# A change to a kernel

A Trainium2 kernel in Tile. Each change is traced through the code before it is run; then its result is given, and at the end why.

## The inputs

From the reference program:

~~~python
D_MODEL = 2048
BATCH = 1
SEQ = 256
DEPTH = 1
ATTN_WIDTH = D_MODEL // 2
CONV_WIDTH = D_MODEL - ATTN_WIDTH
HEAD_DIM = 128
N_HEADS = ATTN_WIDTH // HEAD_DIM
IN_COLS = 3 * ATTN_WIDTH + 2 * CONV_WIDTH
BLOCK = 256
TOP_BLOCKS = 3
Q_CHUNK = 16
CONV_K = 31
N_BUCKETS = 32
MAX_DISTANCE = 128
N_GROUPS = 4
EXPERTS_PER_GROUP = 8
N_EXPERTS = N_GROUPS * EXPERTS_PER_GROUP
EXPERT_TOP_K = 2
D_EXPERT = 256
PLE_DIM = 256
ALPHA = (2 * DEPTH) ** 0.25
BETA = (8 * DEPTH) ** -0.25
LN_EPS = 1e-5
kernel_name = "hymba_moba_conformer_hmoe_deepnorm"
_drawn_inputs = setup_inputs
def setup_inputs(seed: int = 0) -> dict:
    key = jax.random.key(seed)
    ks = jax.random.split(key, 24)
    f32 = jnp.float32
    nrm = lambda k, shape, s: jax.random.normal(k, shape, f32) * s
    return {
        "x": nrm(ks[0], (BATCH, SEQ, D_MODEL), 1.0),
        "p": nrm(ks[1], (DEPTH, BATCH, SEQ, PLE_DIM), 1.0),
        "w_in": nrm(ks[2], (DEPTH, D_MODEL, IN_COLS), D_MODEL ** -0.5),
        "conv_w": nrm(ks[3], (DEPTH, CONV_K, CONV_WIDTH), CONV_K ** -0.5),
        "conv_b": nrm(ks[4], (DEPTH, CONV_WIDTH), 0.02),
        "conv_ln_g": 1.0 + nrm(ks[5], (DEPTH, CONV_WIDTH), 0.02),
        "conv_ln_b": nrm(ks[6], (DEPTH, CONV_WIDTH), 0.02),
        "w_out": nrm(ks[7], (DEPTH, ATTN_WIDTH + CONV_WIDTH, D_MODEL), BETA * D_MODEL ** -0.5),
        "rel_bias": nrm(ks[8], (N_BUCKETS, N_HEADS), 0.5),
        "ln1_g": 1.0 + nrm(ks[9], (DEPTH, D_MODEL), 0.02),
        "ln1_b": nrm(ks[10], (DEPTH, D_MODEL), 0.02),
        "router_g_w": nrm(ks[11], (DEPTH, D_MODEL, N_GROUPS), D_MODEL ** -0.5),
        "router_g_b": nrm(ks[12], (DEPTH, N_GROUPS), 0.01),
        "router_e_w": nrm(ks[13], (DEPTH, D_MODEL, N_EXPERTS), D_MODEL ** -0.5),
        "router_e_b": nrm(ks[14], (DEPTH, N_EXPERTS), 0.01),
        "expert_w_gu": nrm(ks[15], (DEPTH, N_EXPERTS, D_MODEL, 2 * D_EXPERT), D_MODEL ** -0.5),
        "expert_w_down": nrm(ks[16], (DEPTH, N_EXPERTS, D_EXPERT, D_MODEL), BETA * D_EXPERT ** -0.5),
        "ln2_g": 1.0 + nrm(ks[17], (DEPTH, D_MODEL), 0.02),
        "ln2_b": nrm(ks[18], (DEPTH, D_MODEL), 0.02),
        "ple_w": nrm(ks[19], (DEPTH, PLE_DIM, D_MODEL), 0.5 * PLE_DIM ** -0.5),
        "ple_gate_w": nrm(ks[20], (DEPTH, D_MODEL, D_MODEL), D_MODEL ** -0.5),
    }
def setup_inputs(seed=0):
    import zlib
    import numpy as np
    out = dict(_drawn_inputs(seed))
    spreads = {}
    factors = {'conv_b': 3.532,
     'conv_ln_g': 6.003,
     'conv_ln_b': 5.896,
     'router_g_b': 6.491,
     'router_e_b': 5.383,
     'ln2_g': 2.909,
     'ln2_b': 2.928}
    for name, (base, spread) in spreads.items():
        noise = np.random.default_rng([zlib.crc32(name.encode()), seed]).standard_normal(out[name].shape)
        drawn = base * np.exp(spread * noise) if base else spread * noise
        out[name] = __import__('jax').numpy.asarray(drawn.astype(out[name].dtype))
    for name, factor in factors.items():
        out[name] = (out[name] * factor).astype(out[name].dtype)
    return out
~~~

## The kernel

This version passes the check below. Parts that the changes do not touch are left out, as marked.

~~~python
from contextlib import ExitStack, contextmanager
from itertools import product
import numpy as np
import concourse.bass as bass
import concourse.tile as tile
from concourse import mybir
from concourse._compat import with_exitstack
F32 = mybir.dt.float32
F32R = mybir.dt.float32r
I32 = mybir.dt.int32
AF = mybir.ActivationFunctionType
ALU = mybir.AluOpType
AX = mybir.AxisListType
SP = mybir.EngineType.SP
P = 128
T = 256
NT = 2
D = 2048
KT = D // P
NH = 8
CT = 8
CONV_K = 31
NE = 32
EPG = 8
NG = 4
CH = 512
NCH = D // CH
NB = 32
EPS = 1e-5
ALPHA = 2.0 ** 0.25
SCALE = P ** -0.5
RING = 7
RESIDENT = 0
AHEAD = 0
PAIRS = (((15, 32), (3, 128), "resident"), ((7, 64), (9, 64), 0), ((19, 32), (4, 128), 1),
         ((11, 64), (13, 64), None), ((23, 32), (5, 128), 2), ((27, 32), (6, 128), None))
W1 = 5
AFF_LATE = 300
WOUT = ((0, (0, 1)), (1, (0, 1)), (2, (0, 1)), (0, (2, 3)), (1, (2, 3)), (2, (2, 3)), (3, (0, 1, 2, 3)))
TAPS = 1.6
STEPS = 2.5
XS = 1
DENSE_EVERY = 4
FIRST_EVERY = 2
GS = (2, 2)
XTB = 8
TMB = 3
OSB = 4
WARM = (0, 20)
SCB = 3
UB = 6
PTB = 1
WSB = 3
def _t5_bucket(n):
    n = np.maximum(n, 0)
    me = NB // 2
    nf = np.maximum(n, me).astype(np.float32)
    large = me + (np.log(nf / np.float32(me)) / np.log(128 / me) * (NB - me)).astype(np.int32)
    large = np.minimum(large, NB - 1)
    return np.where(n < me, n, large)
def _constants():
    cols, where = [], {}
    def put(name, a):
        full = np.zeros((P, a.shape[1]), np.float32)
        full[: a.shape[0]] = a
        where[name] = (sum(c.shape[1] for c in cols), a.shape[1])
        cols.append(full)
    p = np.arange(P)
    put("ident", np.eye(P))
    put("ones", np.ones((P, P)))
    put("tri", (p[:, None] < p[None, :]).astype(np.float32))
    put("st64", (p[:, None] % 64 == np.arange(64)[None]).astype(np.float32))
    put("st32", (p[:, None] % 32 == np.arange(32)[None]).astype(np.float32))
    put("iota1", np.tile(1 + np.arange(P), (P, 1)))
    put("descg", np.tile(NG - np.arange(NG), (P, 1)))
    put("desce", np.tile(NE - np.arange(NE), (P, 1)))
    e = np.arange(NE)
    put("desce1", np.tile(NE - e + 64, (P, 1)))
    put("kmul", np.full((P, NE), NE))
    put("kneg", np.full((P, NE), -NE))
    last = (e == RESIDENT).astype(np.float32) * 1e5
    put("kdiff", (e + last)[:, None] - (e + last)[None])
    put("iota0", np.tile(e, (NE, 1)))
    put("ecol", e[:, None])
# ... lines 85 to 90 left out
    put("bucket", oh)
    return np.concatenate(cols, 1).astype(np.float32), where
_CONST, _CW = _constants()
_CE = _CW["avg"][0]
_SMALLS = (("convw", CT * CONV_K), ("convb", CT), ("clng", CT), ("clnb", CT), ("relb", NH),
           ("rw", KT * 36), ("rb", 36), ("g1c", KT), ("b1c", KT), ("g2c", KT), ("b2c", KT), ("pT", 2 * T))
_SW, _o = {}, 0
for _n, _s in _SMALLS:
    _SW[_n] = (_o, _s)
    _o += _s
_SN = _o
_SE = _SW["rw"][0]
_RN = _SW["pT"][0] - _SE
@with_exitstack
def tile_trunk(ctx, tc, xT, x, smalls, consts, win_m, win_v, wout, lnrows,
               gu, dn, plew, wgate, out):
    nc = tc.nc
    PE, ACT, DVE, POOL = nc.tensor, nc.scalar, nc.vector, nc.gpsimd
    @contextmanager
    def later(off):
        p = tc.cur_priority
        tc.cur_priority = p + off
        yield
        tc.cur_priority = p
    base = ctx.enter_context(tc.tile_pool(name="base", bufs=1))
    ringp = ctx.enter_context(tc.tile_pool(name="ring", bufs=RING))
    ps = ctx.enter_context(tc.tile_pool(name="ps", bufs=1, space=bass.MemoryType.PSUM))
    dram = ctx.enter_context(tc.tile_pool(name="dram", bufs=1, space=bass.MemoryType.DRAM))
    wsp = ctx.enter_context(tc.tile_pool(name="ws", bufs=WSB))
    rp = ctx.enter_context(tc.tile_pool(name="rp", bufs=1, side="right"))
    NC1 = _CE
    cst = base.tile([P, NC1], F32, name="cst")
    z = [base.tile([P, D], F32, name=f"z{t}") for t in range(NT)]
    epsc = base.tile([P, 1], F32, name="epsc")
    DVE.memset(epsc, EPS)
    stA, stB, stS, stH = (ExitStack() for _ in range(4))
    mp = ctx.enter_context(tc.tile_pool(name="mp", bufs=1, side="right"))
    ap = stA.enter_context(tc.tile_pool(name="ap", bufs=1))
    cst2 = ap.tile([P, _CONST.shape[1] - NC1], F32, name="cst2")
    sml = ap.tile([P, _SE], F32, name="sml")
    def C(name):
        o, n = _CW[name]
        return cst[:, o:o + n] if o < NC1 else cst2[:, o - NC1:o - NC1 + n]
    def S_(name):
        o, n = _SW[name]
        return sml[:, o:o + n]
    def pst(shape, name, tag):
        return ps.tile(shape, F32, tag=tag, bufs={"g": 4, "d": 2, "x": 2}[tag], name=name)
    def load(src, name, into=None):
        t = into or ringp.tile([P, D], F32, tag="ring", name=name)
        nc.sync.dma_start(t, src)
        return t
    def split(src, h, l):
        ACT.copy(h, src)
        return DVE.tensor_tensor(l, src, h.bitcast(F32), op=ALU.subtract)
    taps = []
    due, turn = [0.0], [0]
    rate = [TAPS]
    def step():
        turn[0] = 1 - turn[0]
        i = turn[0] if len(taps) > 1 else 0
        if next(taps[i], taps) is taps:
            taps.pop(i)
    def fill(ins):
        due[0] = min(due[0] + rate[0], 4 * rate[0]) if taps else 0.0
        with tc.issue_after(ins.ins):
            while taps and due[0] >= 1.0:
                due[0] -= 1.0
                step()
    def wsplit(src, name, parts=None):
        h, l = parts or (wsp.tile([P, CH], F32R, tag=f"w{i}", name=f"{name}{i}") for i in "hl")
        fill(split(src, h, l))
        return h, l
    @contextmanager
    def in_order():
# ... lines 166 to 170 left out
        for i in traced[start:]:
            if i.engine in (PE.engine, ACT.engine, DVE.engine):
                if i.engine in prev:
                    tc.add_manual_dep(
# ... lines 175 to 178 left out
    def tok(t):
        return slice(t * P, (t + 1) * P)
    def mm_tok(outs, xh_, xl_, wh, wl, first, last):
        for t, o in enumerate(outs):
            PE.matmul(o, xh_(t), wh, start=first, stop=False)
            PE.matmul(o, xl_(t), wh, start=False, stop=False)
        for t, o in enumerate(outs):
            PE.matmul(o, xh_(t), wl, start=False, stop=last)
    def mm_last(outs, xh_, xl_, items):
        for t, o in enumerate(outs):
            for i, (kt, wh, wl) in enumerate(items):
                PE.matmul(o, xh_(kt, t), wh, start=False, stop=False)
                PE.matmul(o, xl_(kt, t), wh, start=False, stop=False)
                PE.matmul(o, xh_(kt, t), wl, start=False, stop=i == len(items) - 1)
    def warm(n, name):
        if n:
            o = pst([P, CH], f"warm{name}", "x")
            for _ in range(n):
                PE.matmul(o[:, :P], C("ident"), C("ident"), start=True, stop=True)
# ... lines 198 to 210 left out
    wa0 = ringp.tile([P, D], F32, tag="ring", name="wa0")
    wg0 = ringp.tile([P, D], F32, tag="ring", name="wg0")
    xstage = [ringp.tile([P, D], F32, tag="ring", name=f"xT{i}") for i in range(2)]
# ... lines 214 to 218 left out
    xh = [ap.tile([P, 8, T], F32R, name=f"xh{i}") for i in range(2)]
    xl = [ap.tile([P, 8, T], F32R, name=f"xl{i}") for i in range(2)]
    def x_split(q):
        i = q // 2
        for k in range(q % 2 * 4, q % 2 * 4 + 4, XS):
            ks = slice(k, k + XS)
            split(xstage[i].rearrange("p (k t) -> p k t", k=8)[:, ks], xh[i][:, ks], xl[i][:, ks])
    def X(kt):
        return xh[kt // 8][:, kt % 8], xl[kt // 8][:, kt % 8]
    def halves(name):
        return [[mp.tile([P, 2, T], F32R, tag=f"{i}{p}", name=f"{name}{i}{p}") for p in range(KT // 2)] for i in "hl"]
    mixes = halves("mix")
    mixh, mixl = ([m[i // 2][:, i % 2] for i in range(KT)] for m in mixes)
    def quarter(o, w, hf, name, before=None):
        wh, wl = wsplit(w[:, hf * CH:(hf + 1) * CH], f"ws{name}{hf}")
        if before:
            before(hf)
        for k in range(4):
            kt = hf * 4 + k
            a, b = X(kt)
            PE.matmul(o, wh[:, k * P:(k + 1) * P], a, start=kt == 0, stop=False)
            PE.matmul(o, wh[:, k * P:(k + 1) * P], b, start=False, stop=False)
        for k in range(4):
            kt = hf * 4 + k
            PE.matmul(o, wl[:, k * P:(k + 1) * P], X(kt)[0], start=False, stop=kt == KT - 1)
    def projT(m, name, between=(), w=None):
        w = w or load(win_m[m], f"w{name}")
        o = pst([P, CH], f"p{name}", "g")[:, :T]
        for hf in range(4):
            quarter(o, w, hf, name)
            if hf < len(between):
                between[hf]()
        return o
    biasn = ap.tile([P, NH, T], F32, name="biasn")
    def position_bias():
        relm = ap.tile([NB + 1, NH], F32, name="relm")
# ... lines 255 to 258 left out
        wsb = ap.tile([NH, 384], F32, name="wsb")
        ACT.copy(wsb, wps[:NH, :384])
        wdr = dram.tile([NH, P, 384], F32, name="wdr")
# ... lines 262 to 266 left out
    yall = ap.tile([P, CT, T], F32, tag="yall", name="yall")
    cw = S_("convw").rearrange("p (c k) -> p c k", c=CT)
    ysum = ap.tile([P, T], F32, name="ysum")
    def running(total, each, c):
        if c == 1:
            yield DVE.tensor_tensor(total, each[0], each[1], op=ALU.add)
        elif c > 1:
            yield DVE.tensor_tensor(total, total, each[c], op=ALU.add)
    for c in range(CT):
# ... lines 276 to 285 left out
        u = ap.tile([P, ypad + T], F32, tag="u", bufs=UB, name=f"u{c}")
        sg = ap.tile([P, T], F32, tag="sg", bufs=2, name=f"sg{c}")
# ... lines 288 to 292 left out
        def convolve(c, u, y):
            for k in range(1, CONV_K):
                yield DVE.scalar_tensor_tensor(y, u[:, k:k + T], cw[:, c, k:k + 1], y, op0=ALU.mult, op1=ALU.add)
            yield from running(ysum, [yall[:, i] for i in range(CT)], c)
# ... lines 297 to 302 left out
    v = [ap.tile([P, NH * P], F32, name=f"v{t}") for t in range(NT)]
    for c in range(2):
        o = [pst([P, CH], f"pv{c}{t}", "g") for t in range(NT)]
        for g in range(4):
            w = load(win_v[c, g], f"wv{c}{g}")
            for k in range(4):
                kt = g * 4 + k
                wh, wl = wsplit(w[:, k * CH:(k + 1) * CH], f"wsv{c}{kt}")
                a, b = X(kt)
                mm_tok(o, lambda t: a[:, tok(t)], lambda t: b[:, tok(t)], wh, wl, kt == 0, kt == KT - 1)
        for t in range(NT):
            ACT.copy(v[t][:, c * CH:(c + 1) * CH], o[t])
    def conv_norm():
        mean = pst([P, CH], "cmean", "x")[:, :T]
        PE.matmul(mean, C("avg"), ysum, start=True, stop=True)
        sq = [ap.tile([P, ypad + T], F32, tag="u", bufs=UB, name=f"sq{c}")[:, :T] for c in range(CT)]
# ... lines 319 to 324 left out
        crs = ap.tile([P, T], F32, name="crs")
        ctmp = ap.tile([P, T], F32, name="ctmp")
        with tc.issue_after(last_exp[0].ins):
            rstd_of(cvar, crs, ctmp, None)
        yield
        for c in range(CT):
            yield DVE.tensor_tensor(yall[:, c], yall[:, c], crs, op=ALU.mult)
            cs = ap.tile([P, T], F32, tag="sg", bufs=2, name=f"cs{c}")
            with tc.issue_after(last_exp[0].ins):
                last_swish[:] = [
                    ACT.activation(cs, yall[:, c], AF.Silu, bias=S_("clnb")[:, c:c + 1], scale=S_("clng")[:, c:c + 1])]
            yield split(cs, mixh[NH + c], mixl[NH + c])
    last_exp = []
    class Head:
        def __init__(self, h):
            self.h = h
        def scores(self):
# ... lines 342 to 345 left out
            pr = ap.tile([P, 3 * P], F32, tag="pr", bufs=2, name=f"pr{h}")
            DVE.scalar_tensor_tensor(pr[:, 0:P], s[:, 0:P], SCALE, biasn[:, h, P:T], op0=ALU.mult, op1=ALU.add)
            DVE.scalar_tensor_tensor(pr[:, P:], s[:, P:P + T], SCALE, biasn[:, h], op0=ALU.mult, op1=ALU.add)
            nm = ap.tile([P, 2], F32, tag="nm", bufs=2, name=f"nm{h}")
            DVE.tensor_reduce(nm[:, 0:1], pr[:, 0:P], axis=AX.X, op=ALU.max, negate=True)
            DVE.tensor_reduce(nm[:, 1:2], pr[:, P:], axis=AX.X, op=ALU.max, negate=True)
            sm = ap.tile([P, 2], F32, tag="sm", bufs=2, name=f"sm{h}")
            ACT.activation(pr[:, 0:P], pr[:, 0:P], AF.Exp, bias=nm[:, 0:1], accum_out=sm[:, 0:1])
# ... lines 354 to 358 left out
        def turn(self):
            h = self.h
            tp = pst([P, CH], f"tp{h}", "x")
            for i in range(3):
                PE.transpose(tp[:, i * P:(i + 1) * P], self.pr[:, i * P:(i + 1) * P], C("ident"))
            self.pt = ap.tile([P, 3 * P], F32, tag="pt", bufs=PTB, name=f"pt{h}")
            ACT.copy(self.pt, tp[:, :3 * P])
        def values(self):
            h = self.h
            av = pst([P, CH], f"av{h}", "d")[:, :T]
            hs = slice(h * P, (h + 1) * P)
            PE.matmul(av, v[0][:, hs], self.pt[:, 0:T], start=True, stop=False)
            PE.matmul(av[:, P:], v[1][:, hs], self.pt[:, T:], start=False, stop=True)
            split(av, mixh[h], mixl[h])
    prev = None
    for h in range(NH):
# ... lines 375 to 380 left out
        hd.kT = ap.tile([P, T], F32, tag="kT", bufs=2, name=f"kT{h}")
        ACT.copy(hd.kT, pk)
        pq = projT(h, f"q{h}", between=(prev.values,) if prev else ())
        hd.qT = ap.tile([P, T], F32, tag="qT", bufs=2, name=f"qT{h}")
# ... lines 385 to 390 left out
    def after(first, then):
        for g in first:
            yield from g
        yield from then
    taps[:] = [after(list(taps), conv_norm())]
    rate[0] = STEPS
    def drain():
        while taps:
            step()
    dum = rp.tile([P, 1], F32, name="dum")
    def stats(zt, st, c):
        DVE.bn_stats(st[:, c], zt[:, c * CH:(c + 1) * CH])
    def R_(name):
        o, n = _SW[name]
        return rw[:, o - _SE:o - _SE + n]
    def router_setup():
        nc.sync.dma_start(rw, smalls[:, _SE:_SE + _RN])
        for i, rows in enumerate((lng, lnb)):
            for c in range(NCH):
                nc.sync.dma_start(rows[c], lnrows[i:i + 1, c * CH:(c + 1) * CH].to_broadcast([P, CH]))
                scaled = ACT.mul(rows[c], rows[c], ALPHA)
        with tc.issue_after(scaled.ins):
            ACT.activation(dum, epsc, AF.Sqrt)
        rw3 = R_("rw").rearrange("p (k n) -> p k n", k=KT)
        gW = rw3
        bW = sp.tile([P, NT, 2, 192], F32, tag="S", bufs=1, name="bW")
        bW = bW.rearrange("p a b c -> p (a b c)")[:, :KT * 36].rearrange("p (k n) -> p k n", k=KT)
        DVE.tensor_tensor(bW, rw3, R_("b1c").unsqueeze(2).to_broadcast([P, KT, 36]), op=ALU.mult)
        DVE.tensor_tensor(gW, rw3, R_("g1c").unsqueeze(2).to_broadcast([P, KT, 36]), op=ALU.mult)
        gbs = bp.tile([P, 2, 36], F32, name="gbs")
        DVE.tensor_reduce(gbs[:, 0], gW.rearrange("p k n -> p n k"), axis=AX.X, op=ALU.add)
# ... lines 422 to 426 left out
        gb = bp.tile([P, 2, 36], F32, name="gb")
        ACT.copy(gb, gbp)
        return gW, gb
    outs, kept, held = {}, [], []
    for c, gs in WOUT:
        if c not in outs:
            outs[c] = [pst([P, CH], f"po{c}{t}", "d" if c == 2 else "g") for t in range(NT)]
        for g in gs:
# ... lines 435 to 437 left out
            for k in range(4):
                kt = g * 4 + k
                wh, wl = wsplit(w[:, k * CH:(k + 1) * CH], f"wso{c}{kt}")
                if c == 3 and kt >= KT - WSB:
                    held.append((kt, wh, wl))
                else:
                    mm_tok(outs[c], lambda t: mixh[kt][:, tok(t)], lambda t: mixl[kt][:, tok(t)], wh, wl,
                           kt == 0, kt == KT - 1)
        if held:
            mm_last(outs[c], lambda kt, t: mixh[kt][:, tok(t)], lambda kt, t: mixl[kt][:, tok(t)], held)
        if gs[-1] < 3:
            continue
        if c == 0:
            stA.close()
            sp = stS.enter_context(tc.tile_pool(name="sp", bufs=1))
            bp = stB.enter_context(tc.tile_pool(name="bp", bufs=1))
            rw = bp.tile([P, _RN], F32, name="rw")
            lng = [sp.tile([P, CH], F32, tag="Yh", bufs=4, name=f"lng{c}") for c in range(NCH)]
            lnb = [sp.tile([P, CH], F32, tag="Yl", bufs=4, name=f"lnb{c}") for c in range(NCH)]
            st1 = [bp.tile([P, NCH, 6], F32, name=f"st1{t}") for t in range(NT)]
            gW, gb = router_setup()
            hhp = stH.enter_context(tc.tile_pool(name="hhp", bufs=1, side="right"))
# ... lines 460 to 463 left out
        zT = [sp.tile([P, 2, T], F32, tag="XT", bufs=XTB, name=f"zT{c}{j}") for j in range(2)]
# ... lines 465 to 475 left out
        for t, (c, zT), k in product(range(NT), kept, range(4)):
            kt = c * 4 + k
            PE.matmul(lgp[t], zT[k // 2][:, k % 2, tok(t)], gW[:, kt], start=kt == 0, stop=kt == KT - 1)
        kept = []
    def norm_stats(sts, pool, name):
        mv = pool.tile([P, NT, 2], F32, name=f"mv{name}")
        for t in range(NT):
            DVE.bn_aggr(mv[:, t], sts[t])
        r = pool.tile([P, NT], F32, name=f"r{name}")
        tmp = pool.tile([P, NT], F32, name=f"rt{name}")
        rstd_of(mv[:, :, 1], r, tmp, NT)
        nmr = pool.tile([P, NT], F32, name=f"nmr{name}")
        DVE.scalar_tensor_tensor(nmr, mv[:, :, 0], -1.0, r, op0=ALU.mult, op1=ALU.mult)
        return [(mv[:, t, 0:1], r[:, t:t + 1], nmr[:, t:t + 1]) for t in range(NT)]
    hTh, hTl = halves("hT")
    gbc = rp.tile([P, 4, KT], F32, name="gbc")
    for i, n in enumerate(("g1c", "b1c", "g2c", "b2c")):
        DVE.tensor_copy(gbc[:, i], R_(n))
    def hT(a, kt):
        return lambda t: a[kt // 2][:, kt % 2, tok(t)]
    def first_norm(c):
        cs = slice(c * CH, (c + 1) * CH)
        for t in range(NT):
            ACT.activation(z[t][:, cs], z[t][:, cs], AF.Identity, bias=mvr[t][2], scale=mvr[t][1])
    def turned(c, norm):
        tps_ = []
        for j in range(2):
            tp = pst([P, 2, T], f"tr{norm}{c}{j}", "x")
            for k in range(2):
                kt = c * 4 + j * 2 + k
                for t in range(NT):
                    PE.transpose(tp[:, k, t * P:(t + 1) * P], z[t][:, kt * P:(kt + 1) * P], C("ident"))
            tps_.append(tp)
        return tps_
    def hidden(c, tps_, pool, tag, bufs, norm):
        tmps = []
        for j, tp in enumerate(tps_):
            tmp = pool.tile([P, 2, T], F32, tag=tag, bufs=bufs, name=f"tm{norm}{c}{j}")
            for k in range(2):
                kt = c * 4 + j * 2 + k
                g_, b_ = (gbc[:, 2 * norm + i, kt:kt + 1] for i in range(2))
                if j:
                    DVE.tensor_scalar(tmp[:, k], tp[:, k], g_, b_, op0=ALU.mult, op1=ALU.add)
                else:
                    ACT.activation(tmp[:, k], tp[:, k], AF.Identity, bias=b_, scale=g_)
            tmps.append(tmp)
        yield
        for j, tmp in enumerate(tmps):
            kt = c * 4 + j * 2
            split(tmp, hTh[kt // 2], hTl[kt // 2])
    hz = []
    def first_split(c):
        hz.append(hhp.tile([P, 2, NT, CH], F32R, tag="hh", bufs=4, name=f"hz{c}"))
        for t in range(NT):
            split(z[t][:, c * CH:(c + 1) * CH], hz[c][:, 0, t], hz[c][:, 1, t])
    def first_affine(c):
        cs = slice(c * CH, (c + 1) * CH)
        for t in range(NT):
            DVE.tensor_tensor(z[t][:, cs], z[t][:, cs], lng[c], op=ALU.mult)
            DVE.tensor_tensor(z[t][:, cs], z[t][:, cs], lnb[c], op=ALU.add)
    order = rp.tile([1, NE], I32, name="order")
    comb = rp.tile([P, NT, NE], F32, name="comb")
    def sources(src):
        kind, i = src
        if kind == "static":
            gs = [gu[i, g] for g in range(4)]
            ds_ = [dn[i, k] for k in range(2)]
        else:
            e = nc.values_load(order[0:1, i:i + 1], engines=[SP], min_val=0, max_val=NE - 1,
                               skip_runtime_bounds_check_because="an expert's index from a permutation")
            gs = [gu[bass.ds(e, 1), g].rearrange("o p f -> (o p) f") for g in range(4)]
            ds_ = [dn[bass.ds(e, 1), k].rearrange("o p f -> (o p) f") for k in range(2)]
        return f"{kind[0]}{i}", gs, ds_
    def down_at(k, n):
        o = k * 1024 + n % 2 * CH
        return slice(o, o + CH)
    last_silu = []
    def activate(nat, w, name):
        at = rp.tile([P, T], F32, tag="at", bufs=2, name=f"at{name}")
        last_silu[:] = [ACT.activation(at, nat[:, :T], AF.Silu)]
        DVE.scalar_tensor_tensor(at, at, w, nat[:, T:], op0=ALU.mult, op1=ALU.mult)
        return at
    class Dense:
        def __init__(self, src, cw_):
            self.cw_ = cw_
            self.name, self.gs, self.ds_ = sources(src)
            self.gp, self.ws = {}, {}
            self.at = 0
        def fetch(self, g, into=None):
            self.gp[g] = load(self.gs[g], f"gu{self.name}{g}", into)
        def fetch_down(self):
            self.dp = [load(self.ds_[k], f"dn{self.name}{k}") for k in range(2)]
        def prep(self, kt, parts=None):
            if kt // 4 not in self.gp:
                self.fetch(kt // 4)
            k = kt % 4
            self.ws[kt] = wsplit(self.gp[kt // 4][:, k * CH:(k + 1) * CH], f"wsg{self.name}{kt}", parts)
        def prep_high(self, kt):
            h, l = (wsp.tile([P, CH], F32R, tag=f"w{i}", name=f"wsg{self.name}{kt}{i}") for i in "hl")
            ACT.copy(h, self.gp[kt // 4][:, kt % 4 * CH:(kt % 4 + 1) * CH])
            self.ws[kt] = h, l
        def prep_low(self, kt):
            h, l = self.ws[kt]
            DVE.tensor_tensor(l, self.gp[kt // 4][:, kt % 4 * CH:(kt % 4 + 1) * CH], h.bitcast(F32), op=ALU.subtract)
        def mm(self, kt):
            if kt == 0:
                self.F = [pst([P, CH], f"F{self.name}_{t}", "g") for t in range(NT)]
            wh, wl = self.ws.pop(kt)
            mm_tok(self.F, hT(hTh, kt), hT(hTl, kt), wh, wl,
                   kt == 0, kt == KT - 1)
            self.at = kt + 1
        def first_half(self):
            while self.at < KT:
                kt = self.at
                if kt not in self.ws:
                    self.prep(kt)
                self.mm(kt)
                if self.at % 4 == 0:
                    yield
        def steps(self):
            yield from self.first_half()
            yield from self.down()
        def down(self):
            name = self.name
            ah = rp.tile([P, 2, T], F32R, tag="dah", name=f"dah{name}")
            al = rp.tile([P, 2, T], F32R, tag="dal", name=f"dal{name}")
            for t in range(NT):
                at = activate(self.F[t], self.cw_(t), f"{name}{t}")
                tp = pst([P, 2, P], f"dtp{name}{t}", "x")
                for k in range(2):
                    PE.transpose(tp[:, k], at[:, k * P:(k + 1) * P], C("ident"))
                split(tp, ah[:, :, t * P:(t + 1) * P], al[:, :, t * P:(t + 1) * P])
            if not hasattr(self, "dp"):
                self.fetch_down()
            dp = self.dp
            for n in range(NCH):
                cs = slice(n * CH, (n + 1) * CH)
                o = [pst([P, CH], f"do{name}{n}{t}", "g") for t in range(NT)]
                for k in range(2):
                    wh, wl = wsplit(dp[n // 2][:, down_at(k, n)], f"wsd{name}{n}{k}")
                    mm_tok(o, lambda t: ah[:, k, tok(t)], lambda t: al[:, k, tok(t)], wh, wl, k == 0, k == 1)
                for t in range(NT):
                    DVE.tensor_tensor(z[t][:, cs], z[t][:, cs], o[t], op=ALU.add)
                if n == 1:
                    yield
            yield
    resident = Dense(("static", RESIDENT), lambda t: comb[:, t, RESIDENT:RESIDENT + 1])
    for g in range(4):
        resident.fetch(g, hhp.tile([P, D], F32, tag="hh", bufs=4, name=f"pre{g}"))
    resident.prep(0, [bp.tile([P, CH], F32R, name=f"early{i}") for i in "hl"])
    if AHEAD:
        resident.fetch_down()
    def rt(name, n):
        return bp.tile([P, NT, n], F32, name=name)
    lg = rt("lg", 36)
    perm = bp.tile([NE, NE], F32, name="perm")
    sc = rp.tile([P, 2, NT, NE], F32, name="sc")
    poss = sc[:, 0]
    combs = sc[:, 1]
    def selection():
        G_ = lg[:, :, 0:NG]
        E_ = lg[:, :, NG:]
# ... lines 638 to 642 left out
        gm, gq, gmq, gmask = rt("gm", 1), rt("gq", NG), rt("gmq", 1), rt("gmask", NG)
        DVE.tensor_reduce(gm, G_, axis=AX.X, op=ALU.max)
        ngm = rt("ngm", 1)
        DVE.tensor_scalar(ngm, gm, -1.0, None, op0=ALU.mult)
        for t in range(NT):
            DVE.scalar_tensor_tensor(gq[:, t], G_[:, t], gm[:, t], C("descg"), op0=ALU.is_equal, op1=ALU.mult)
        DVE.tensor_reduce(gmq, gq, axis=AX.X, op=ALU.max)
        for t in range(NT):
            DVE.tensor_scalar(gmask[:, t], gq[:, t], gmq[:, t], -1e30, op0=ALU.is_lt, op1=ALU.mult)
# ... lines 652 to 657 left out
        for t in range(NT):
            DVE.max(mx[:, t], el[:, t])
        for t in range(NT):
            DVE.scalar_tensor_tensor(ka[:, t], el[:, t], mx[:, t, 0:1], C("desce1"), op0=ALU.is_equal, op1=ALU.mult)
            DVE.scalar_tensor_tensor(kb[:, t], el[:, t], mx[:, t, 1:2], C("desce"), op0=ALU.is_equal, op1=ALU.mult)
        DVE.tensor_tensor(ka, ka, kb, op=ALU.add)
        for t in range(NT):
            DVE.max(kx[:, t], ka[:, t])
        for t in range(NT):
            DVE.tensor_scalar(Aas[:, t], ka[:, t], kx[:, t, 1:2], None, op0=ALU.is_ge)
        pg_, rr, gd = rt("pg_", 1), rt("rr", 1), rt("gd", NG)
        def exponentials():
            for t in range(NT):
                ACT.activation(gd[:, t], G_[:, t], AF.Exp, bias=ngm[:, t], accum_out=pg_[:, t])
            for t in range(NT):
                ACT.activation(rr[:, t], mx[:, t, 0:1], AF.Exp, bias=mx[:, t, 1:2], scale=-1.0)
        picked.extend((exponentials, pg_, rr, ka, kx, Aas))
        yield
        D_ = pst([P, CH], "cnt", "d")[:NE, :NE]
# ... lines 677 to 682 left out
        kgt = bp.tile([NE, NE], F32, name="kgt")
        DVE.tensor_scalar(kgt, D_, 0.0, None, op0=ALU.is_gt)
        rank = bp.tile([NE, 1], F32, name="rank")
# ... lines 686 to 691 left out
    def places(pg_, rr, ka, kx, Aas):
        den, c1, c2 = (rt(n, 1) for n in ("den", "c1", "c2"))
        pm, cmb2 = rt("pm", NE), rt("cmb2", NE)
        pos = pst([P, NT, NE], "pos", "x")
        PE.matmul(pos[:, 0], C("tri"), Aas[:, 0], start=True, stop=True)
        PE.matmul(pos[:, 1], C("ones"), Aas[:, 0], start=True, stop=False)
        PE.matmul(pos[:, 1], C("tri"), Aas[:, 1], start=False, stop=True)
        DVE.scalar_tensor_tensor(den, rr, 1.0, pg_, op0=ALU.add, op1=ALU.mult)
        DVE.reciprocal(c1, den)
        DVE.tensor_tensor(c2, c1, rr, op=ALU.mult)
        DVE.scalar_tensor_tensor(pm, pos, 1.0, Aas, op0=ALU.add, op1=ALU.mult)
        for t in range(NT):
            DVE.tensor_scalar(comb[:, t], ka[:, t], kx[:, t, 0:1], c1[:, t], op0=ALU.is_equal, op1=ALU.mult)
            DVE.tensor_scalar(cmb2[:, t], ka[:, t], kx[:, t, 1:2], c2[:, t], op0=ALU.is_equal, op1=ALU.mult)
        DVE.tensor_tensor(comb, comb, cmb2, op=ALU.add)
        yield
        tps = pst([P, CH], "tps", "d")
        for t in range(NT):
            PE.transpose(tps[:NE, t * P:(t + 1) * P], pm[:, t], C("ident"))
            PE.transpose(tps[:NE, T + t * P:T + (t + 1) * P], comb[:, t], C("ident"))
        yield
        tsb = bp.tile([NE, 2 * T], F32, name="tsb")
        ACT.copy(tsb, tps[:NE])
        yield
        srt = pst([P, 2, NT, NE], "srt", "d")
        for i in range(2):
            for t in range(NT):
                PE.matmul(srt[:, i, t], tsb[:, i * T + t * P:i * T + (t + 1) * P], perm, start=True, stop=True)
        DVE.tensor_copy(sc, srt)
        yield
    def gather_steps(blocks, name, info, XT):
        S = sp.tile([P, NT, 2, 192], F32R, tag="S", bufs=1, name=f"S{name}")
        for b, (r0, M) in enumerate(blocks):
            G = P // M
            W = P + 64 if G == 4 else P
            io = C("iota1")[:, :M].unsqueeze(1).to_broadcast([P, G, M])
            Sw = sp.tile([P, NT, P], F32, tag="Sw", name=f"Sw{name}{b}")
            for t in range(NT):
                DVE.tensor_tensor(
                    S[:, t, b, :P].rearrange("p (g m) -> p g m", g=G), io,
                    poss[:, t, r0:r0 + G].unsqueeze(2).to_broadcast([P, G, M]), op=ALU.is_equal)
                if G == 4:
                    DVE.tensor_copy(S[:, t, b, P:W], S[:, t, b, :W - P].bitcast(F32))
                DVE.tensor_tensor(
                    Sw[:, t].rearrange("p (g m) -> p g m", g=G),
                    S[:, t, b, :P].bitcast(F32).rearrange("p (g m) -> p g m", g=G),
                    combs[:, t, r0:r0 + G].unsqueeze(2).to_broadcast([P, G, M]), op=ALU.mult)
            wp = pst([P, 2], f"wp{name}{b}", "x")
            for t in range(NT):
                PE.matmul(wp[:, 0:1], Sw[:, t], C("ones")[:, 0:1], start=t == 0, stop=t == 1)
            w = sp.tile([P, 1], F32, tag="w", bufs=4, name=f"w{name}{b}")
            ACT.copy(w, wp[:, 0:1])
            info.append((r0, M, w, S, f"{name}{b}"))
        yield
        for q in range(8):
            xp = pst([P, 2, T], f"xp{name}{q}", "x")
            for k in range(2):
                kt = q * 2 + k
                i = 0
                o_ = kt % 4 * P
                for t in range(NT):
                    for part in range(2):
                        PE.matmul(xp[:, k].rearrange("p (b s) -> p b s", b=2), hz[kt // 4][:, part, t, o_:o_ + P],
                                  S[:, t, :, :P], start=i == 0, stop=i == 3)
                        i += 1
            xs = sp.tile([P, 2, T], F32, tag="XT", bufs=XTB, name=f"XT{name}{q}")
            kt = 2 * q
            ACT.activation(xs[:, 0], xp[:, 0], AF.Identity, bias=gbc[:, 1, kt:kt + 1], scale=gbc[:, 0, kt:kt + 1])
            kt += 1
            DVE.tensor_scalar(xs[:, 1], xp[:, 1], gbc[:, 0, kt:kt + 1], gbc[:, 1, kt:kt + 1],
                              op0=ALU.mult, op1=ALU.add)
            XT.append(xs)
            yield
    def normed_half(c, j):
        cs = slice(c * CH + j * 256, c * CH + (j + 1) * 256)
        for t in range(NT):
            ACT.activation(z[t][:, cs], z[t][:, cs], AF.Identity, bias=mvr[t][2], scale=mvr[t][1])
    def turn_half(c, j):
        tp = pst([P, 2, T], f"tr0{c}{j}", "x")
        for k, t in product(range(2), range(NT)):
            kt = c * 4 + j * 2 + k
            PE.transpose(tp[:, k, tok(t)], z[t][:, kt * P:(kt + 1) * P], C("ident"))
        return tp
    def scaled_half(c, j, tp, eng):
        tmp = sp.tile([P, 2, T], F32, tag="XT", bufs=XTB, name=f"tm0{c}{j}")
        for k in range(2):
            kt = c * 4 + j * 2 + k
            g_, b_ = (gbc[:, i, kt:kt + 1] for i in range(2))
            if eng[k] == "v":
                DVE.tensor_scalar(tmp[:, k], tp[:, k], g_, b_, op0=ALU.mult, op1=ALU.add)
            else:
                ACT.activation(tmp[:, k], tp[:, k], AF.Identity, bias=b_, scale=g_)
        return tmp
    def high_half(c, j, tmp):
        ACT.copy(hTh[2 * c + j], tmp)
    def low_half(c, j, tmp):
        DVE.tensor_tensor(hTl[2 * c + j], tmp, hTh[2 * c + j].bitcast(F32), op=ALU.subtract)
    picked = []
    with in_order():
        resident.prep_high(1)
        mvr = norm_stats(st1, bp, "n1")
        warm(W1, "r1")
        sel = selection()
        normed_half(0, 0)
        tp0 = turn_half(0, 0)
        normed_half(0, 1)
        tp1 = turn_half(0, 1)
        tm0 = scaled_half(0, 0, tp0, "aa")
        high_half(0, 0, tm0)
        next(sel)
        exponentials, *picked = picked
        exponentials()
        next(sel)
        low_half(0, 0, tm0)
        resident.mm(0)
        tm1 = scaled_half(0, 1, tp1, "aa")
        high_half(0, 1, tm1)
        next(sel)
        resident.prep_low(1)
        resident.mm(1)
        pl_ = places(*picked)
        next(pl_)
        low_half(0, 1, tm1)
        first_norm(1)
        next(pl_)
        next(pl_)
        resident.prep(2)
        next(pl_)
        first = [], []
        gs_ = gather_steps(PAIRS[0][:2], "p0", *first)
        next(gs_)
        tpn = {}
        for kt in range(2, KT + 2):
            c, k = kt // 4, kt % 4
            if kt < KT:
                if kt + 1 < KT:
                    resident.prep(kt + 1)
                resident.mm(kt)
            if k == 0 and c:
                next(gs_)
            if kt in (2, 4):
                first_norm(2 + c)
            if k == 1 and c:
                next(gs_)
            if k == 2 and c + 1 < NCH:
                tps_ = [turn_half(c + 1, j) for j in range(2)]
                tms_ = [scaled_half(c + 1, j, tps_[j], "av") for j in range(2)]
                for j in range(2):
                    high_half(c + 1, j, tms_[j])
                    low_half(c + 1, j, tms_[j])
            if k == 2 and c < NCH:
                first_split(c)
    stB.close()
    stC = ExitStack()
    cp = stC.enter_context(tc.tile_pool(name="cp", bufs=1))
    def settled():
        for c in range(NCH):
            first_affine(c)
            if c % 2:
                yield
        yield from resident.down()
    sums = {}
    def block(info, XT, b, before_down=None, done=None):
        r0, M, w, S, name = info
        G = P // M
        st = {128: None, 64: "st64", 32: "st32"}[M]
        srcs = [sources(("rank", r0 + e)) for e in range(G)]
        folds = []
        for e in range(G):
            _, gs, _ = srcs[e]
            s0 = b * P + e * M
            pg = pst([P, CH], f"pg{name}{e}", "g")
            for g in range(4):
                gp = load(gs[g], f"gu{name}{e}{g}")
                for k in range(4):
                    kt = g * 4 + k
                    j = kt % G
                    PE.matmul(pg[j * M:(j + 1) * M], XT[kt // 2][:, kt % 2, s0:s0 + M],
                              gp[:, k * CH:(k + 1) * CH],
                              start=kt < G, stop=kt >= KT - G, tile_position=(0, j * M) if G > 1 else None)
                yield
            if G > 1:
                pgs = cp.tile([P, CH], F32, tag="pgs", bufs=4, name=f"pgs{name}{e}")
                ACT.copy(pgs, pg)
                folds.append(pgs)
        if G > 1:
            nat = pst([P, CH], f"nat{name}", "g")
            for e in range(G):
                PE.matmul(nat[e * M:(e + 1) * M], C(st), folds[e], start=True, stop=True,
                          tile_position=(0, e * M))
        else:
            nat = pg
        at = activate(nat, w, name)
        tp = pst([P, 2, P], f"atp{name}", "x")
        for k in range(2):
            PE.transpose(tp[:, k], at[:, k * P:(k + 1) * P], C("ident"))
        aT = cp.tile([P, 2, P], F32, tag="aT", bufs=2, name=f"aT{name}")
        DVE.tensor_copy(aT, tp)
        tabs = []
        for n in range(2 if G == 4 else 1):
# ... lines 892 to 894 left out
            sct = cp.tile([P, T], F32R, tag="sct", bufs=SCB, name=f"sct{name}{n}")
# ... lines 896 to 900 left out
        for hf in range(2):
# ... lines 902 to 908 left out
            Yh = {n: sp.tile([P, CH], F32R, tag="Yh", bufs=4, name=f"Yh{name}{n}") for n in ns}
            Yl = {n: sp.tile([P, CH], F32R, tag="Yl", bufs=4, name=f"Yl{name}{n}") for n in ns}
            for e0 in range(0, G, two):
# ... lines 912 to 914 left out
                for e in es:
                    src = srcs[e][2][hf]
                    if final:
                        dp[e] = ringp.tile([P, D], F32, tag="ring", name=f"dn{name}{e}{hf}")
# ... lines 919 to 933 left out
            if closing:
                with in_order():
                    for n in ns:
                        split(dps[n], Yh[n], Yl[n])
                        sct = tabs[n % 2 if G == 4 else 0]
                        for t in range(NT):
# ... lines 940 to 944 left out
                    warm(WARM[1], "n2")
                return
            for n in ns:
                split(dps[n], Yh[n], Yl[n])
            for n in ns:
                for t in range(NT):
                    o = pst([P, CH], f"so{name}{n}{t}", "x")
                    ts_ = slice(t * P, (t + 1) * P)
                    sct = tabs[n % 2 if G == 4 else 0]
                    with tc.issue_after(mmi.ins):
                        PE.matmul(o, sct[:, ts_], Yh[n], start=True, stop=False)
                        PE.matmul(o, sct[:, ts_], Yl[n], start=False, stop=True)
# ... lines 957 to 960 left out
    st2 = [rp.tile([P, NCH, 6], F32, name=f"st2{t}") for t in range(NT)]
    def done(t, c):
        stats(z[t], st2[t], c)
    def dense(side):
        if side == "resident":
            return settled()
        return Dense(("rank", side), lambda t: combs[:, t, side:side + 1]).steps()
    ple = []
    def embedding(pool):
        pT = pool.tile([P, 2, T], F32, name="pT")
        o_ = _SW["pT"][0]
        nc.sync.dma_start(pT, smalls[:, o_:o_ + 2 * T].rearrange("p (k t) -> p k t", k=2))
        pw = [load(plew[k], f"pw{k}") for k in range(2)]
        ple.extend(pool.tile([P, D], F32, name=f"ple{t}") for t in range(NT))
        yield
        for c in range(NCH):
            cs = slice(c * CH, (c + 1) * CH)
            for t in range(NT):
                pl = pst([P, CH], f"pl{c}{t}", "g")
                for k in range(2):
                    PE.matmul(pl, pT[:, k, t * P:(t + 1) * P], pw[k][:, cs], start=k == 0, stop=k == 1)
                ACT.copy(ple[t][:, cs], pl)
            yield
    nxt, coming = [first], [iter(())]
    for i, (b0, b1, side) in enumerate(PAIRS):
        info, XT = nxt[0]
        def ahead():
            if i + 1 < len(PAIRS):
                info, XT = [], []
                nxt[0] = info, XT
                coming[0] = gather_steps(PAIRS[i + 1][:2], f"p{i + 1}", info, XT)
        def gathering(n):
            for _ in range(n):
                next(coming[0], None)
        last = done if i == len(PAIRS) - 1 else None
        if last:
            stH.close()
            gp_ = ctx.enter_context(tc.tile_pool(name="gp", bufs=1, side="right"))
            sd = embedding(gp_)
        s0 = block(info[0], XT, 0, ahead if b0[1] == 32 else None, last if b0[1] == 32 else None)
        s1 = block(info[1], XT, 1, None if b0[1] == 32 else ahead, None if b0[1] == 32 else last)
        if not last:
            sd = dense(side) if side is not None else iter(())
        if b0[1] == 32:
            every = FIRST_EVERY if side == "resident" else DENSE_EVERY
            m = 0
            for n in range(16):
                next(s0)
                m += 1
                for _ in range((n + 1) * 6 // 16 - n * 6 // 16):
                    next(s1)
                    m += 1
                if m >= every:
                    m -= every
                    next(sd, None)
            for _ in s1:
                pass
            for _ in s0:
                gathering(GS[0])
                m += 1
                if m >= every:
                    m -= every
                    next(sd, None)
        else:
            n = 0
            for st_ in (s0, s1):
                for _ in st_:
                    gathering(GS[1])
                    n += 1
                    if n % 4 == 2:
                        next(sd, None)
        for _ in sd:
            pass
        gathering(9)
    stC.close()
    stS.close()
    dp_ = ctx.enter_context(tc.tile_pool(name="dp", bufs=1))
    wgp = {g: load(wgate[0, g], f"wg0{g}") for g in (2, 3, 0, 1)}
    g2 = gp_.tile([P, D], F32, name="g2")
    b2 = dp_.tile([P, D], F32, name="b2")
    nc.sync.dma_start(g2, lnrows[2:3].to_broadcast([P, D]))
    nc.sync.dma_start(b2, lnrows[3:4].to_broadcast([P, D]))
    gates = {}
    def normed(p):
        ps_, n, o_ = slice(p * 256, (p + 1) * 256), p // 2, p % 2 * 256
        src = [sums[t, n][:, o_:o_ + 256] if (t, n) in sums else z[t][:, ps_] for t in range(NT)]
        ACT.activation(z[0][:, ps_], src[0], AF.Identity, bias=mvr[0][2], scale=mvr[0][1])
        DVE.tensor_scalar(z[1][:, ps_], src[1], mvr[1][0], mvr[1][1], op0=ALU.subtract, op1=ALU.mult)
    def turned2(p):
        tp = pst([P, 2, T], f"trH{p}", "x")
        for k, t in product(range(2), range(NT)):
            kt = 2 * p + k
            PE.transpose(tp[:, k, tok(t)], z[t][:, kt * P:(kt + 1) * P], C("ident"))
        return tp
    def hidden2(p, i, tp):
        tmp = dp_.tile([P, 2, T], F32, tag="tmH", bufs=TMB, name=f"tmH{p}")
        for k in range(2):
            kt = 2 * p + k
            g_, b_ = (gbc[:, 2 + j, kt:kt + 1] for j in range(2))
            if i % 2:
                DVE.tensor_scalar(tmp[:, k], tp[:, k], g_, b_, op0=ALU.mult, op1=ALU.add)
            else:
                ACT.activation(tmp[:, k], tp[:, k], AF.Identity, bias=b_, scale=g_)
        split(tmp, hTh[p], hTl[p])
    def gate_high(kt):
        h, l = (wsp.tile([P, CH], F32R, tag=f"w{i}", name=f"wse0{kt}{i}") for i in "hl")
        ACT.copy(h, wgp[kt // 4][:, kt % 4 * CH:(kt % 4 + 1) * CH])
        gates[kt] = h, l
    def gate_prep(kt):
        if kt not in gates:
            gate_high(kt)
        h, l = gates[kt]
        DVE.tensor_tensor(l, wgp[kt // 4][:, kt % 4 * CH:(kt % 4 + 1) * CH], h.bitcast(F32), op=ALU.subtract)
    def gate_mm(kt):
        wh, wl = gates.pop(kt)
        mm_tok(o, hT(hTh, kt), hT(hTl, kt), wh, wl, kt == order2[0], kt == order2[-1])
    with tc.issue_after(last_silu[0].ins):
        ACT.activation(dum, epsc, AF.Sqrt)
    o = [pst([P, CH], f"pe0{t}", "d") for t in range(NT)]
    pairs = (4, 5, 6, 7, 0, 1, 2, 3)
    order2 = [2 * p + k for p in pairs for k in range(2)]
    NP = len(pairs)
    with in_order():
        for kt in order2[:3]:
# ... lines 1085 to 1089 left out
        gate_prep(kt0)
        tps_ = []
        for k in range(2):
            tp = pst([P, T], f"trF{k}", "x")
            for t in range(NT):
                PE.transpose(tp[:, tok(t)], z[t][:, (kt0 + k) * P:(kt0 + k + 1) * P], C("ident"))
            tps_.append(tp)
        tmp = dp_.tile([P, 2, T], F32, tag="tmH", bufs=TMB, name="tmHF")
        ga, ba, gb_, bb = (gbc[:, 2 + j, kt0 + k:kt0 + k + 1] for k in range(2) for j in range(2))
        ACT.activation(tmp[:, 0], tps_[0], AF.Identity, bias=ba, scale=ga)
        DVE.tensor_scalar(tmp[:, 1], tps_[1], gb_, bb, op0=ALU.mult, op1=ALU.add)
        for k in range(2):
            split(tmp[:, k], hTh[kt0 // 2][:, k], hTl[kt0 // 2][:, k])
        gate_prep(order2[1])
        normed(pairs[2])
# ... lines 1105 to 1121 left out
    def affine(c):
        cs = slice(c * CH, (c + 1) * CH)
        for rows, op in ((g2, ALU.mult), (b2, ALU.add)):
            for t in range(NT):
                yield DVE.tensor_tensor(z[t][:, cs], z[t][:, cs], rows[:, cs], op=op)
    def gated(c, o, n):
        for t in range(NT):
            for h in range(n):
                w = CH // n
                cs, os = slice(c * CH + h * w, c * CH + (h + 1) * w), slice(h * w, (h + 1) * w)
                sg = dp_.tile([P, w], F32, tag=f"osg{n}", bufs=OSB, name=f"osg{c}{t}{h}")
                ACT.activation(sg, o[t][:, os], AF.Sigmoid)
                yield DVE.tensor_tensor(sg, sg, ple[t][:, cs], op=ALU.mult)
                yield DVE.tensor_tensor(sg, sg, z[t][:, cs], op=ALU.add)
                nc.sync.dma_start(out[t * P:(t + 1) * P, cs], sg)
    rate[0] = 1.0
    taps.append(affine(0))
    for c in range(1, NCH):
        taps += [affine(c), gated(c - 1, o, 1)]
        o = [pst([P, CH], f"pe{c}{t}", "g") for t in range(NT)]
        held = []
        for kt in range(KT):
            if kt % 4 == 0:
                w = load(wgate[c, kt // 4], f"wg{c}{kt // 4}")
            k = kt % 4
            wh, wl = wsplit(w[:, k * CH:(k + 1) * CH], f"wse{c}{kt}")
            if c == NCH - 1 and kt >= KT - WSB:
                held.append((kt, wh, wl))
            else:
                mm_tok(o, hT(hTh, kt), hT(hTl, kt), wh, wl, kt == 0, kt == KT - 1)
        drain()
    mm_last(o, lambda kt, t: hT(hTh, kt)(t), lambda kt, t: hT(hTl, kt)(t), held)
    for _ in gated(NCH - 1, o, 2):
        pass
def _layout(i):
# ... lines 1157 to 1164 left out
    def put(name, v):
        o, n = _SW[name]
        sm[:v.shape[0], o:o + n] = v.reshape(v.shape[0], n)
# ... lines 1168 to 1171 left out
    rw = np.concatenate([a["router_g_w"][0], a["router_e_w"][0]], 1)
    put("rw", rw.reshape(KT, P, 36).transpose(1, 0, 2))
    put("rb", np.concatenate([a["router_g_b"][0], a["router_e_b"][0]])[None])
    put("g1c", a["ln1_g"][0].reshape(KT, P).T)
    put("b1c", a["ln1_b"][0].reshape(KT, P).T)
    put("g2c", a["ln2_g"][0].reshape(KT, P).T)
    put("b2c", a["ln2_b"][0].reshape(KT, P).T)
    put("relb", a["rel_bias"])
    put("pT", a["p"][0, 0].T.reshape(2, P, T).transpose(1, 0, 2))
    d["smalls"] = sm
    d["consts"] = _CONST
    d["win_m"] = f(w.reshape(KT, P, 40, P).transpose(2, 1, 0, 3).reshape(40, P, D))
    def chunks(m, nc_):
        return f(m.reshape(4, 4, P, nc_, CH).transpose(3, 0, 2, 1, 4).reshape(nc_, 4, P, D))
    d["win_v"] = chunks(w[:, 2048:3072], 2)
    d["wout"] = chunks(a["w_out"][0], NCH)
# ... lines 1188 to 1191 left out
    d["wgate"] = chunks(a["ple_gate_w"][0], NCH)
    return d
def kernel(**inputs):
    import concourse.bacc as _bacc
# ... lines 1196 to 1199 left out
    for name, a in _layout(inputs).items():
        arrays[f"in_{name}_dram"] = a
        args.append(nc.dram_tensor(f"in_{name}_dram", a.shape, mybir.dt.from_np(a.dtype), kind="ExternalInput").ap())
    o = nc.dram_tensor("out_0_dram", (T, D), F32, kind="ExternalOutput").ap()
    with _tile.TileContext(nc) as tc:
        tile_trunk(tc, *args, o)
    r = _run(nc, [arrays], core_ids=[0])
    return r.results[0]["out_0_dram"].reshape(1, T, D)
~~~

## The check

Each version is built for the chip and then run in the instruction-level simulator with its race detector on. The run must end, and the outputs must be finite and agree with the reference within bounds. A version can fail by a data race, a semaphore race, a deadlock, NaN or inf, wrong values, a read of memory that it has not written, or a refusal by the build. The simulator fills memory that was never written with NaN and refuses most reads of bytes that still belong to an earlier tile. Tile gives a tile its slot at its first write; tiles of one tag take their slots in the order in which the code first writes them, while other ready work may be reordered; a deadlock over slots is found when the kernel is built.

## Change 1, to the kernel above

~~~diff
--- before.py
+++ after.py
@@ -35,6 +35,7 @@
 PAIRS = (((15, 32), (3, 128), "resident"), ((7, 64), (9, 64), 0), ((19, 32), (4, 128), 1),
          ((11, 64), (13, 64), None), ((23, 32), (5, 128), 2), ((27, 32), (6, 128), None))
 W1 = 5
+LATE = 8
 AFF_LATE = 300
 WOUT = ((0, (0, 1)), (1, (0, 1)), (2, (0, 1)), (0, (2, 3)), (1, (2, 3)), (2, (2, 3)), (3, (0, 1, 2, 3)))
 TAPS = 1.6
@@ -527,7 +528,8 @@
     def first_split(c):
         hz.append(hhp.tile([P, 2, NT, CH], F32R, tag="hh", bufs=4, name=f"hz{c}"))
         for t in range(NT):
-            split(z[t][:, c * CH:(c + 1) * CH], hz[c][:, 0, t], hz[c][:, 1, t])
+            last = split(z[t][:, c * CH:(c + 1) * CH], hz[c][:, 0, t], hz[c][:, 1, t])
+        return last
     def first_affine(c):
         cs = slice(c * CH, (c + 1) * CH)
         for t in range(NT):
@@ -808,20 +810,30 @@
         high_half(0, 1, tm1)
         next(sel)
         resident.prep_low(1)
+        low_half(0, 1, tm1)
+        first_norm(1)
         resident.mm(1)
         pl_ = places(*picked)
         next(pl_)
-        low_half(0, 1, tm1)
-        first_norm(1)
+        resident.prep(2)
         next(pl_)
+        resident.mm(2)
         next(pl_)
-        resident.prep(2)
+        resident.prep(3)
+        tps_ = [turn_half(1, j) for j in range(2)]
+        tms_ = [scaled_half(1, j, tps_[j], "aa") for j in range(2)]
         next(pl_)
         first = [], []
         gs_ = gather_steps(PAIRS[0][:2], "p0", *first)
+        resident.mm(3)
         next(gs_)
-        tpn = {}
-        for kt in range(2, KT + 2):
+        first_split(0)
+        for j in range(2):
+            high_half(1, j, tms_[j])
+            low_half(1, j, tms_[j])
+        first_norm(2)
+        resident.prep(4)
+        for kt in range(4, KT + 2):
             c, k = kt // 4, kt % 4
             if kt < KT:
                 if kt + 1 < KT:
@@ -829,8 +841,8 @@
                 resident.mm(kt)
             if k == 0 and c:
                 next(gs_)
-            if kt in (2, 4):
-                first_norm(2 + c)
+            if kt == 4:
+                first_norm(3)
             if k == 1 and c:
                 next(gs_)
             if k == 2 and c + 1 < NCH:
@@ -840,13 +852,14 @@
                     high_half(c + 1, j, tms_[j])
                     low_half(c + 1, j, tms_[j])
             if k == 2 and c < NCH:
-                first_split(c)
+                settle = first_split(c)
     stB.close()
     stC = ExitStack()
     cp = stC.enter_context(tc.tile_pool(name="cp", bufs=1))
     def settled():
         for c in range(NCH):
-            first_affine(c)
+            with tc.issue_after(settle.ins):
+                first_affine(c)
             if c % 2:
                 yield
         yield from resident.down()
@@ -1002,12 +1015,15 @@
         if not last:
             sd = dense(side) if side is not None else iter(())
         if b0[1] == 32:
+            late = LATE if side == "resident" else 0
+            def beside(n):
+                return max(n - late, 0) * 6 // (16 - late)
             every = FIRST_EVERY if side == "resident" else DENSE_EVERY
             m = 0
             for n in range(16):
                 next(s0)
                 m += 1
-                for _ in range((n + 1) * 6 // 16 - n * 6 // 16):
+                for _ in range(beside(n + 1) - beside(n)):
                     next(s1)
                     m += 1
                 if m >= every:
~~~

### Trace

1. The diff, hunk by hunk.
   - `LATE = 8` is new.
   - `first_split` now returns its last `split` result. It writes `hz` (tag `hh`, 4 slots).
   - The opening of the `in_order()` block is re-sequenced: `low_half(0, 1)`, `first_norm(1)`, preps 2 to 4, mm 2 and 3, the chunk 1 turn, `first_split(0)` and `first_norm(2)` are peeled out.
   - The loop starts at 4, and `first_norm(3)` runs at kt 4.
   - `settle` keeps the last `first_split` result. `settled` wraps `first_affine` in `tc.issue_after(settle.ins)`.
   - `beside(n)` delays `s1` against `s0` in the first pair.

2. Is every K-tile still prepared and multiplied once, in order? `mm(0)` uses the `early` pair, and `mm(1)` follows `prep_high(1)` and `prep_low(1)`. Then come prep 2, mm 2, prep 3, mm 3 and prep 4. At kt=4 the loop does prep 5, mm 4. At kt=9 it does prep 10, mm 9. At kt=15 there is no prep, and mm 15 carries `stop`. At kt=16 and 17 there is only gather work. `start=kt == 0` stays with `mm(0)`, so the accumulation group in `F` is intact.

3. Does each mm find its activations? `mm(1)` reads `hTh[0]`/`hTl[0]`, written by `high_half(0, 0)` and `low_half(0, 0)`. `mm(2)` and `mm(3)` read index 1: `high_half(0, 1, tm1)` comes before `next(sel)`, and `low_half(0, 1, tm1)` comes before `mm(1)`. `mm(4)` to `mm(7)` read indices 2 and 3, filled by the peeled `high_half(1, j)`/`low_half(1, j)` pair before the loop. At kt=6 the loop turns chunk 2, and mm 8 comes later. At kt=10 it turns chunk 3, ahead of mm 12. All are covered.

4. Does each transpose see normalized `z`? Chunk 1: `first_norm(1)` precedes `turn_half(1, j)`. Chunk 2: `first_norm(2)` sits before the loop and the turn is at kt=6. Chunk 3: `first_norm(3)` is at kt=4 and the turn at kt=10. Each chunk is normalized once: the old condition gave 2 at kt=2 and 3 at kt=4, and both are accounted for.

5. `wh`/`wl` have 3 slots. Since `in_order()` appears to chain each engine (its body is partly left out), a first write traced before the last reader of the slot it needs could deadlock. Tiles 1, 2, 3 fill the slots. Tile 4 needs tile 1's slot, and `resident.mm(1)` is already traced. Tile 5 at kt=4 needs tile 2's slot, with mm 2 traced. Tile 6 at kt=5 needs mm 3, also traced. `l` of tile 1 is written in `prep_low(1)`, before `prep(2)`, so the first writes keep tag order.

6. `hh` has 4 slots, all held by `pre0` to `pre3`. Could `hz0` be written while `pre0` still has readers to come? `pre0` serves preps 0 to 3, and `resident.prep(3)` is traced before `first_split(0)`. `hz1` comes at kt=6, where prep 7 has just been traced; `hz2` at kt=10 follows prep 11, and `hz3` at kt=14 follows prep 15. Both shapes take 8 KiB per partition (2·2·512·4 and 2048·4 bytes). No cycle arises.

7. PSUM tag `x` has 2 slots. The printed order is now `warm`, `tr000`, `tr001`, `pos`, `tr010`, `tr011`, `wp`, `wp`, then `xp`. `pos` is last read by `pm` inside the first `next(pl_)`, before the chunk 1 turn. `tr010` and `tr011` are read by `scaled_half` in the very next statement, before `wp`. Tag `d`: `cnt`, `tps`, `srt` keep their order, and the ACT copy to `tsb` comes before `srt`. The left-out `selection` lines keep their position relative to all of these except `low_half` and `first_norm`, which come after the last `next(sel)` both ways.

8. The generator `places` has four yields, and four `next(pl_)` remain, so `sc` is written before the first `next(gs_)` reads `poss` and `combs`. The first gather step reads no `hz`. Then q=0 at kt=4 and q=1 at kt=5 read `hz[0]`, appended before the loop. q=2 and 3 at kt=8 and 9 read `hz[1]` from kt=6. q=6 and 7 at kt=16 and 17 read `hz[3]` from kt=14. There are nine `next(gs_)` as before.

9. `XT` has 8 slots. The order stays tm00, tm01, tm10, tm11, q0, q1, tm20, tm21, q2, q3, tm30, tm31, q4 to q7. At q7, seven gathered tiles are live and one slot is free, because both tm3 tiles had their readers at kt=10. `scaled_half(..., "aa")` only puts both halves on ScalarE, which reads PSUM and writes fp32 SBUF. The Trainium skill's PSUM page lists ScalarE as able to read PSUM, so the operand is legal. ScalarE and VectorE accesses to a shared bank remain dependencies that Tile tracks.

10. `settle`: does it exist, and of the right kind? It is assigned at kt=6, 10 and 14. The last is the `DVE.tensor_tensor` that `split` returns, and `fill` already takes `.ins` from such a value. `first_affine` traces only DVE work, so each instruction gains an edge to an earlier instruction on its own engine. `first_split` reads `z` and does not depend on the affine, so the edge closes no loop. No `yield` lies inside the `with`, so it wraps nothing else.

11. `beside`: with late=8, values for n=8, 9, 10, 11, 12, 13, 14, 15, 16 are 0, 0, 1, 2, 3, 3, 4, 5, 6. That is six steps of `s1`, as before. With late=0 the expression reduces to `n * 6 // 16`, the old one. There is no division by zero.

12. Could a scatter add into `z` now be traced before the affine, giving wrong values? For the first pair `every` is 2, and `m` rises by one per trip at first. `next(sd)` therefore falls at n=1 (chunks 0, 1), n=3 (chunks 2, 3), n=5 and n=7 (the two parts of `down`). `s1` first runs at n=9, and its first four steps only multiply the gate and up weights. Every affine is traced well ahead of any write of `z` by `block`. The `lng`/`lnb` tiles in tags `Yh`/`Yl` also have all their readers traced before `Yh` is needed.

13. PSUM tag `g`, 4 slots: `F` holds 2 until n=5, and `s0` holds one `pg`. From n=5 `down` holds two `do` tiles at a time beside `pg`; `s1` adds its `pg` only at n=9, when `down` is finished. The peak is 3, below the limit. In the ring of 7, `down` holds two tiles and each `gp` is consumed before its yield. `sct`, `at` and `aT` are still first written by `s1` before `s0` reaches its own in the tail; the left-out `block` lines are entered in that same relative order.

14. Removed `tpn = {}` has no printed reader. The local `last` in `first_split` does not touch the outer `last`. No pool, tile or shape is added, so space does not grow.

15. Weighing: no step left a fault open. The riskiest new access is the write of `hz0` into `pre0`'s slot before the loop, closed by `resident.prep(3)` being traced above `first_split(0)`. Next comes the delayed `s1` against the affine, closed by the `next(sd)` calls at n=1 and n=3. The remaining risk sits in the left-out parts of `in_order`, `selection` and `block`. The forecast is a pass.

Verdict before the run: it passes the check (chance of passing: 91 in 100).

### Result

The version passed the check.

## Why change 1 passed

A near version deadlocked:

~~~text
DeadlockException: Deadlock detected!
Tile Sp1_5053 (needed by I-5055, InstTensorTensor from kernel.py::732) is waiting for a slot of tag 'S' of pool 'sp' (bufs=1); all of that tag's slots are held by Sp0_4334.
Tile wpp00_4342 (needed by I-4343, InstMatmult from kernel.py::743) is waiting for a slot of tag 'x' of pool 'ps' (bufs=2); all of that tag's slots are held by tr010_4312, tr011_4317.
Tile Swp01_4347 (needed by I-4349, InstTensorTensor from kernel.py::737) is waiting for a slot of tag 'Sw' of pool 'sp' (bufs=1); all of that tag's slots are held by Swp00_4335.
[cut]
~~~

From that version to this one:

~~~diff
--- before.py
+++ after.py
@@ -822,4 +822,5 @@
         resident.prep(3)
         tps_ = [turn_half(1, j) for j in range(2)]
+        tms_ = [scaled_half(1, j, tps_[j], "aa") for j in range(2)]
         next(pl_)
         first = [], []
@@ -827,5 +828,4 @@
         resident.mm(3)
         next(gs_)
-        tms_ = [scaled_half(1, j, tps_[j], "av") for j in range(2)]
         first_split(0)
         for j in range(2):
~~~

Tag `x` has two PSUM slots. `turn_half(1, 0)` and `turn_half(1, 1)` fill both with `tr010` and `tr011`. The first `next(gs_)` then needs a slot for `wp`, at `wp = pst([P, 2], f"wp{name}{b}", "x")`. The slots come free only when `scaled_half` has read the turned tiles.

Here `tms_ = [scaled_half(1, j, tps_[j], "aa") for j in range(2)]` stands directly after the turn and before `next(gs_)`, so both readers precede the first write of `wp`.

The near version traced `scaled_half` after `next(gs_)`. It also passed "av" where this one passes "aa"; that choice does not matter to the cycle, since at least one half of each tile is read on ScalarE, where the gather's `ACT.copy(w, wp[:, 0:1])` was traced earlier. Its message says `wpp00_4342` waits for tag `x`, held by `tr010_4312, tr011_4317`. `Swp01_4347` waits for `Swp00_4335`, whose reader is the `wp` matmul. `Sp1_5053` waits for `Sp0_4334`, further down. Most likely `in_order()`, partly left out, held the `scaled_half` instructions behind the gather's on their engines, which closed the cycle.

The rule comes from the message and the check's slot rule: inside an ordered region, a tile's readers must be traced before a later tile that needs its slot, if their engines would otherwise hold them behind work that waits for that later tile. In the kernel before the change, the chunk 1 turn stood in the loop, after the first `next(gs_)`, with `scaled_half` on the next line. The near version's deadlock is found at build, so no program reaches a chip.

The trace in hindsight. The forecast was right. Step 7 decided it: it listed the tag `x` order and saw that `tr010` and `tr011` "are read by `scaled_half` in the very next statement, before `wp`". Step 15 ranked `hz0` in `pre0`'s slot as the riskiest access instead; that place is closed too, but the near run shows that the tag `x` place is the one a small move breaks.

The recounts hold: nine `next(gs_)`, four `next(pl_)`, the `beside` values, and `next(sd)` at n=1, 3, 5 and 7.

Steps 5, 7 and 13 rested partly on left-out lines of `in_order`, `selection` and `block`; the pass settles those doubts for the build and the simulator.

To carry over. When work is hoisted inside an ordered region, list the tiles of each small-count PSUM tag in traced order, and check that every reader of at least one of the tiles holding all the slots is traced before the next tile of that tag is written.
